# A change to a kernel

A Trainium2 kernel in raw Bass. Each change is traced through the code before it is run; then its result is given, and at the end why.

## The inputs

From the reference program:

~~~python
D_MODEL = 2048
BATCH = 1
SEQ = 256
DEPTH = 2
CHUNK = 64
N_A = DEPTH // 2
N_B = DEPTH - N_A
CONV_WIDTH = 31
SB_HEADS = 16
SB_HEAD_DIM = D_MODEL // SB_HEADS
Q_BLOCK = 128
PEER_HEADS = 8
N_KEYS = 128
N_EXPERTS = N_KEYS * N_KEYS
PEER_TOPK = 16
D_QUERY = 256
D_QHALF = D_QUERY // 2
TOKEN_BLOCK = 128
ALPHA = (2.0 * DEPTH) ** 0.25
DEEPNORM_BETA = (8.0 * DEPTH) ** -0.25
LN_EPS = 1e-5
kernel_name = "yoco_conformer_stickbreaking_peer"
_drawn_inputs = setup_inputs
def setup_inputs(seed: int = 0) -> dict:
    key = jax.random.key(seed)
    ks = jax.random.split(key, 20)
    D = D_MODEL
    f32 = jnp.float32
    nrm = lambda k, shape, scale: jax.random.normal(k, shape, f32) * scale
    return {
        "x": jax.random.normal(ks[0], (BATCH, SEQ, D), f32),
        "conv_w_in": nrm(ks[1], (N_A, D, 2 * D), D ** -0.5),
        "conv_b_in": nrm(ks[2], (N_A, 2 * D), 0.02),
        "conv_w_dw": nrm(ks[3], (N_A, CONV_WIDTH, 1, D), CONV_WIDTH ** -0.5),
        "conv_b_dw": nrm(ks[4], (N_A, D), 0.02),
        "conv_ln_g": 1.0 + nrm(ks[5], (N_A, D), 0.02),
        "conv_ln_b": nrm(ks[6], (N_A, D), 0.02),
        "conv_w_out": nrm(ks[7], (N_A, D, D), D ** -0.5 * DEEPNORM_BETA),
        "conv_b_out": nrm(ks[8], (N_A, D), 0.02),
        "attn_w_kv": jnp.concatenate([
            nrm(ks[9], (D, D), D ** -0.5),
            nrm(ks[10], (D, D), D ** -0.5 * DEEPNORM_BETA)], axis=1),
        "attn_w_q": nrm(ks[11], (N_B, D, D), D ** -0.5),
        "attn_w_o": nrm(ks[12], (N_B, D, D), D ** -0.5 * DEEPNORM_BETA),
        "peer_w_q": nrm(ks[13], (DEPTH, D, PEER_HEADS * D_QUERY), D ** -0.5),
        "peer_sub_keys": nrm(ks[14], (DEPTH, PEER_HEADS, 2, N_KEYS, D_QHALF), D_QHALF ** -0.5),
        "peer_u": nrm(ks[15], (DEPTH, N_EXPERTS, D), D ** -0.5),
        "peer_v": nrm(ks[16], (DEPTH, N_EXPERTS, D), DEEPNORM_BETA),
        "ln_g": 1.0 + nrm(ks[17], (DEPTH, 2, D), 0.02),
        "ln_b": nrm(ks[18], (DEPTH, 2, D), 0.02),
    }
def setup_inputs(seed=0):
    import zlib
    import numpy as np
    out = dict(_drawn_inputs(seed))
    spreads = {}
    factors = {}
    for name, (base, spread) in spreads.items():
        noise = np.random.default_rng([zlib.crc32(name.encode()), seed]).standard_normal(out[name].shape)
        drawn = base * np.exp(spread * noise) if base else spread * noise
        out[name] = __import__('jax').numpy.asarray(drawn.astype(out[name].dtype))
    for name, factor in factors.items():
        out[name] = (out[name] * factor).astype(out[name].dtype)
    return out
~~~

## The kernel

This version passes the check below. Parts that the changes do not touch are left out, as marked.

~~~python
from contextlib import ExitStack
import concourse.bass as bass
from concourse import mybir
F32 = mybir.dt.float32
F32R = mybir.dt.float32r
U32 = mybir.dt.uint32
ALU = mybir.AluOpType
ACT = mybir.ActivationFunctionType
AX_X = mybir.AxisListType.X
P = 128
LN_EPS = 1e-5
TOPK = 16
# ... lines 13 to 26 stand in the diff
LN_HEAD = 9
HEAD_STEPS = 31
# ... lines 29 to 34 left out
def build(nc, x, conv_w_in, conv_b_in, conv_w_dw, conv_b_dw, conv_ln_g, conv_ln_b, conv_w_out, conv_b_out,
          attn_w_kv, attn_w_q, attn_w_o, peer_w_q, peer_sub_keys, peer_u, peer_v, ln_g, ln_b, out):
    _, S, D = x.shape
    KC = D // P
    TB = S // P
# ... lines 40 to 42 left out
    LAYERS, PH, _, NKEY, DQ = peer_sub_keys.shape
# ... lines 44 to 49 left out
    HALF = D // 2
# ... lines 51 to 56 left out
    ALPHA = (2.0 * LAYERS) ** 0.25
# ... lines 58 to 63 left out
    Q = D // 512
    PANELS = 8
    assert TB == 2 and KC == 16 and Q == 4 and NKEY == P and DQ == P and HC == KC
    P_OUT, P_WQ = 2 * PANELS, [3 * PANELS, 8 * PANELS]
    P_K, P_V, P_Q, P_O = 4 * PANELS, 5 * PANELS, 6 * PANELS, 7 * PANELS
# ... lines 69 to 73 left out
    U_OUT, U_WQ = first_half(P_OUT), [first_half(n) for n in P_WQ]
    U_K, U_V, U_Q, U_O = first_half(P_K), first_half(P_V), first_half(P_Q), first_half(P_O)
    TOKEN_MAJOR = (range(U_OUT, U_OUT + HALVES), range(U_V, U_V + HALVES), range(U_O, U_O + HALVES))
    with ExitStack() as ctx:
        def sb(name, shape, dt=F32):
            return ctx.enter_context(nc.sbuf_tensor(name, shape, dt))
        def sem(name):
            return ctx.enter_context(nc.semaphore(name))
        ps = ctx.enter_context(nc.psum_tensor("ps", [P, 8, 512], F32))
        x_tok = sb("x_tok", [P, TB, D])
# ... lines 84 to 91 left out
        ident = sb("ident", [P, P])
        alpha_ident = sb("alpha_ident", [P, P])
        ones = sb("ones", [P, P])
# ... lines 95 to 116 left out
        x_hi = nc.alloc_sbuf_tensor_at("x_hi", [P, KC, S], F32R, offset=x_chan_at)
        x_lo = nc.alloc_sbuf_tensor_at("x_lo", [P, KC, S], F32R, offset=work_at + 4 * 12288)
# ... lines 119 to 128 left out
        more_add = nc.alloc_sbuf_tensor_at("more_add", [P, 2, HALF], F32, offset=x_chan_at + 4 * 2048)
# ... lines 130 to 154 left out
        bias_row = view(11300, D)
# ... lines 156 to 177 left out
        x_loaded, vec_loaded, bias_loaded = sem("x_loaded"), sem("vec_loaded"), sem("bias_loaded")
# ... lines 179 to 182 left out
        g_row = [sem(f"g_row{i}") for i in range(G_RING)]
# ... lines 184 to 186 left out
        xt_ready, xt_taken = sem("xt_ready"), sem("xt_taken")
        first_sum = sem("first_sum")
        bank_sum = sem("bank_sum")
        x_split = sem("x_split")
        conv_split, o_split = sem("conv_split"), sem("o_split")
        w_rounded, w_split = sem("w_rounded"), sem("w_split")
# ... lines 193 to 198 stand in the diff
        shifted, squared = sem("shifted"), sem("squared")
        ln_steps = [sem(f"ln_steps{i}") for i in range(4)]
# ... lines 201 to 222 left out
        mix_ready, mix_taken = sem("mix_ready"), sem("mix_taken")
        x_scaled, dense_sum = sem("x_scaled"), sem("dense_sum")
        act_tick = sem("act_tick")
        v_taken = sem("v_taken")
# ... lines 227 to 260 left out
        def turned_banks(h):
            return ps[:, Q + 2 * h:Q + 2 * h + 2, :].rearrange("p a (b c) -> p (a b) c", c=P)
# ... lines 263 to 269 stand in the diff
            return (LN_STEPS - early_banks(n)) * tb
        def row_done(n, tb, q):
            return norm_at(n, tb) + LN_HEAD - early_banks(n) + q + 1
        def tail_tile(j):
            return work[:, j * HALF:(j + 1) * HALF]
        def tail_weight(j):
            return work[:, TAIL * HALF + j // TB * P:TAIL * HALF + (j // TB + 1) * P]
        def dense_bank(tb, q):
            return Q * tb + q
        def coef_bank(tb):
            return (Q + 2) * tb
        def mix_bank(tb, b):
            return 2 * tb + b
        def add_sum(tb):
            return ps[:, Q * tb:Q * tb + Q // 2, :].rearrange("p a b -> p (a b)")
# ... lines 285 to 288 left out
        def _(sp):
            for tb in range(TB):
                sp.dma_start(x_tok[:, tb, :], x[0, tb * P:(tb + 1) * P, :]).then_inc(x_loaded, 16)
            def by_columns(w):
                return w.rearrange("(c p) n -> p c n", p=P)
            def load_chan(w, n, col):
                sp.dma_start(panel_chan(n % RING), by_columns(w)[:, :, col:col + 256]).then_inc(panel[n % RING], 16)
            def load_rows(n):
                if n and n % 2 == 0:
                    sp.wait_ge(ln_steps[n - 1], norm_at(n - 1, TB))
                for i, w in enumerate((ln_g, ln_b)):
                    sp.dma_start(ln_rows[:, i, :], w[n // 2, n % 2:n % 2 + 1, :].partition_broadcast(P)) \
                      .then_inc(rows_loaded, 16)
            def load_keys(layer):
                sp.dma_start(sk_raw, peer_sub_keys[layer].rearrange("h c k d -> k (h c) d")).then_inc(sk_loaded, 16)
# ... lines 304 to 306 left out
            sp.dma_start(vec_raw[0:NB_IN, :], conv_b_in.rearrange("l (r p) -> (l r) p", p=P)).then_inc(vec_loaded, 16)
            for i, w in enumerate((conv_b_dw, conv_ln_g, conv_ln_b)):
                at = NB_IN + i * KC
                sp.dma_start(vec_raw[at:at + KC, :], w.rearrange("l (r p) -> (l r) p", p=P)).then_inc(vec_loaded, 16)
# ... lines 311 to 317 stand in the diff
            with sp.Fori(1, 2 * PANELS // RING) as i:
                for s in range(RING):
                    sp.wait_ge(proj, 2 * RING * i + (2 * s - 2 * RING + (2 if s % 2 else 3)))
                    sp.dma_start(panel_chan(s), by_columns(w_in)[:, :, bass.ds(i * 512 + ((s % 2) * D + (s // 2) * 256), 256)]) \
                      .then_inc(panel[s], 16)
            def load_split(w, n, p, token_major=False, col=0):
                local = n - P_OUT
                if local < 2:
                    sp.wait_ge(proj, IN_HALVES - 5 + local)
                elif n >= P_K + 2 or n < P_K:
                    sp.wait_ge(w_split, 2 * (local - 1))
# ... lines 329 to 332 left out
                sp.dma_start(to, src).then_inc(panel[local % 2], 16)
# ... lines 334 to 339 left out
            def load_v(layer):
                rows = peer_v[layer]
                full = NKEY // D_RING - 1
                sp.wait_ge(u_used, (layer * TB * GROUPS + 1) * ND + 1)
                sp.wait_ge(u_turned, (layer * TB * GROUPS + 1) * 2 * NT + 2)
                with sp.Fori(0, full) as i:
                    for k in range(D_RING):
                        sp.wait_ge(d_used, i * D_RING + (layer * NKEY + k + 1))
                        sp.dma_start(all_v[:, k, :], rows[bass.ds(i * (D_RING * P) + k * P, P), HALF:D]).then_inc(v_all[k], 16)
                sp.wait_ge(mix_taken, 2 + BATCHES * TB * (layer + 1))
# ... lines 350 to 375 left out
            for tb in range(TB):
                for half in range(2):
                    sp.wait_ge(ln_steps[3], row_done(3, tb, 2 * half + 1))
                    cols = slice(half * (D // 2), (half + 1) * (D // 2))
# ... lines 380 to 382 left out
        def _(pool):
# ... lines 384 to 397 left out
            def split_half(u):
                pool.wait_ge(w_rounded, u + 1)
                pool.wait_ge(proj, buffer_free(u))
                whole = u in TOKEN_MAJOR[0]
                for q in range(Q):
                    part = slice(q * 512, (q + 1) * 512) if whole else (slice(None), slice(q * Q, (q + 1) * Q))
                    last = pool.tensor_tensor(out=half_as(w_lo, u)[:, part] if whole else half_as(w_lo, u)[:, part[1], :],
                                              in0=raw_half(u)[:, part] if whole else raw_half(u)[:, part[1], :],
                                              in1=(half_as(w_hi, u)[:, part] if whole else half_as(w_hi, u)[:, part[1], :]).bitcast(F32),
                                              op=ALU.subtract)
                last.then_inc(w_split, 1)
            for layer in range(LAYERS):
# ... lines 410 to 437 left out
                for u in range(HALVES):
# ... lines 439 to 444 left out
                    if u == HALVES - 2:
                        pool.wait_ge(w_split, U_WQ[layer] + HALVES - 2)
                        for s in range(2, 4):
                            issue(first_tile(s), 0, s, first_row(s))
                pool.wait_ge(w_split, U_WQ[layer] + HALVES)
# ... lines 450 to 463 left out
                per = G_RING // TB
                opened = OPEN_GATHERS // G_RING
                copied = layer * (TB * GROUPS + V_COPIES) + TB * GROUPS - opened
                def gather_add(n):
                    pool.wait_ge(g_used, layer * ADDS + n + 1)
# ... lines 469 to 475 stand in the diff
                pool.wait_ge(slot_taken, layer * TB + 2)
                for r in range(ROUNDS):
                    for m in range(SETS // 2, SETS):
                        n = r * SETS + m
                        pool.wait_ge(set_made, layer * ROUNDS * SETS + n + 1)
# ... lines 481 to 486 stand in the diff
                    gather_add(n)
# ... lines 488 to 497 left out
                with pool.Fori(opened // 2, LOOP_ADDS // (2 * G_RING)) as i:
                    for half in range(2):
                        gather_adds(half, bass.ds(i * (2 * per) + half * per, per), per, i * 2 + (copied + half + 1),
                                    i * (2 * G_RING) + (layer * ADDS + half * G_RING + 1))
# ... lines 502 to 509 left out
                if layer == 0:
                    pool.wait_ge(w_split, U_K)
# ... lines 512 to 514 left out
        def _(pe):
# ... lines 516 to 519 left out
            def turn_x(n):
                for tb in range(TB):
                    if n == 0 and tb == 0:
                        pe.wait_ge(x_loaded, 16 * TB)
                    for j in range(KC // 4):
                        if n:
                            pe.wait_ge(ln_steps[n - 1], row_done(n - 1, tb, j))
                        for c in range(4):
                            mm = pe.transpose(ps[:, Q * tb + j, c * P:(c + 1) * P],
                                              x_tok[:, tb, (4 * j + c) * P:(4 * j + c + 1) * P], ident[:, :])
                        mm.then_inc(xt_ready, 1)
# ... lines 531 to 552 stand in the diff
                                           skip_group_check=True)
                    return mm
                for k in range(KC):
                    pe.wait_ge(w_split, u0 + k + 1)
                    ready(k)
                    mm = multiply(k, 0)
                    if k < KC - 2:
                        multiply(k, 1).then_inc(proj, 1)
                mm.then_inc(first_sum, 1)
                for k in range(KC - 2, KC):
                    multiply(k, 1).then_inc(proj, 1)
            def residual(tb, q):
                return pe.matmul(ps[:, Q * tb + q, :], alpha_ident[:, :], x_tok[:, tb, q * 512:(q + 1) * 512],
# ... lines 566 to 575 stand in the diff
                    panel_now = 2 * (bank // 2) + kind
                    if bank % 2 == 0:
# ... lines 578 to 592 left out
            pe.transpose(ps[:, 6, 0:nv], vec_raw[0:nv, :], ident[0:nv, 0:nv]).then_inc(vec_t, 1)
            RT = W * KC // 4
            for r in range(4):
                mm = pe.transpose(ps[:, 7, r * RT:(r + 1) * RT], taps_raw[0:RT, r, :], ident[0:RT, 0:RT])
            mm.then_inc(vec_t, 1)
            for bank in range(1, 4):
                hidden_bank(0, bank)
            hidden(1, 2)
            pe.wait_ge(conv_steps, tap_at(PILOT))
            pe.wait_ge(vec_taken, 2)
            for k in range(PILOT):
# ... lines 604 to 615 stand in the diff
                mm = pe.matmul(ps[:, 7, 0:S], mean_ones, conv[:, n, :], start=(n == 0), stop=(n == KC - 1), skip_group_check=True)
                if n == KC - 1:
                    mm.then_inc(ch_stat, 1)
                pe.wait_ge(squared, n + 1)
# ... lines 620 to 628 stand in the diff
                pe.wait_ge(sk_loaded, 16 * (layer + 1))
                for j in range(HC // 4):
                    pe.wait_ge(x_split, 16 * layer + j + 1)
# ... lines 632 to 638 stand in the diff
                        for m in range(2):
# ... lines 640 to 646 stand in the diff
                            for tb in range(TB):
                                mm = pe.matmul(ps[:, j, S + tb * P:S + (tb + 1) * P], q_now[:, j, tb * P:(tb + 1) * P],
# ... lines 649 to 652 left out
                def turn_numbers():
                    pe.wait_ge(route[layer], part_at(1, 1) + PART_INDEX)
                    for tb in range(TB):
                        for c in range(2):
                            mm = pe.transpose(ps[:, tb, c * P:(c + 1) * P], row_e[:, tb, c, :], ident[:, :])
                        mm.then_inc(numbers_ready, 1)
                def turn_coef(tb):
                    pe.wait_ge(numbers_taken, (layer + 1) * TB)
                    pe.wait_ge(coef_done, layer * TB + tb + 1)
                    pe.transpose(ps[:, coef_bank(tb), 0:P], coef[:, tb, :], ident[:, :]).then_inc(slot_ready, 1)
# ... lines 663 to 725 left out
                for tb in range(TB):
                    for q in range(Q // 2):
                        mm = residual(tb, q)
                    mm.then_inc(x_scaled, 1)
# ... lines 730 to 749 left out
                pe.wait_ge(g_used, G_RING + layer * ADDS + TILES - TAIL)
                for j in range(0, TAIL, TB):
                    pe.wait_ge(tail_diag, layer * (TAIL // TB) + j // TB + 1)
                    pe.wait_ge(tail_row[j], (layer + 1) * 16)
                    for q in range(Q // 2):
                        mm = pe.matmul(ps[:, q, :], tail_weight(j), tail_tile(j)[:, q * 512:(q + 1) * 512],
                                       start=False, stop=True, skip_group_check=True)
# ... lines 757 to 770 stand in the diff
                    multiply_chan(U_Q + h, 6 + h % 2)
                if t == HEADS - 1:
                    pe.wait_ge(chunk_taken, 8 + 48)
                    for b in (6, 7):
                        residual(b // Q, b % Q)
                if 0 <= t + 1 < HEADS:
                    h = t + 1
                    pe.wait_ge(chunk_taken, 8 + 32 + h + 1)
# ... lines 779 to 782 left out
                if 0 <= t - 3:
# ... lines 784 to 790 left out
                    pe.matmul(ps[:, b, P:S], v_tok[:, 1, h * P:(h + 1) * P], att[:, h % 5, S:AW],
                              start=False, stop=True, skip_group_check=True).then_inc(o_ready, 1)
                if 0 <= t - 1 < HEADS:
# ... lines 794 to 798 left out
                    pe.matmul(ps[:, b, 0:S], tri[:, :], soft[:, h % 3, 0:S], start=True, stop=False, skip_group_check=True)
                    pe.matmul(ps[:, b, P:S], ones[:, :], soft[:, h % 3, S:AW], start=False, stop=True, skip_group_check=True)
                    pe.matmul(ps[:, b, S:AW], tri[:, :], soft[:, h % 3, S:AW], start=True, stop=True,
                              skip_group_check=True).then_inc(rest_ready, 1)
            for b in range(6):
                if b == 4:
                    pe.wait_ge(o_split, HEADS)
                residual(b // Q, b % Q)
            split_tok(U_O, o_hi, o_lo, lambda k: None, True)
            peer(1)
        @block.scalar
        def _(act):
            act.sem_inc(chunk_taken, 8)
# ... lines 812 to 826 stand in the diff
                act.activation(v[:, 1:2], v[:, 0:1], ACT.Sqrt).then_inc(ln_act[n], 1)
            def round_half(u):
# ... lines 829 to 832 left out
                act.activation(half_as(w_hi, u), raw_half(u), ACT.Copy).then_inc(w_rounded, 1)
            def exp_of(layer, tb, half):
# ... lines 835 to 841 stand in the diff
            act.activation(taps[:, :], ps[:, 7, 0:W * KC], ACT.Copy).then_inc(vec_taken, 1)
            act.wait_ge(vec_taken, 2)
            def gate_bias(at):
                return vec[:, bass.ds(at, 1)] if not isinstance(at, int) else vec[:, at:at + 1]
            def gate_of(i, b):
                act.wait_ge(proj, i * 8 + (2 * b + 2))
                act.sem_inc(act_tick, 1)
                act.wait_ge(glu_done, i * 4 + (b + 3))
# ... lines 850 to 853 left out
                act.wait_ge(shifted, k + count)
                act.activation(squares[:, k:k + count, :], conv[:, k:k + count, :], ACT.Square).then_inc(squared, count)
# ... lines 856 to 871 stand in the diff
            act.wait_ge(ch_steps, 4)
            act.activation(ch_rstd[:, 1, :], ch_rstd[:, 0, :], ACT.Sqrt).then_inc(ch_act, 1)
            act.preload_act_table(ACT.Silu)
            def swish(k):
# ... lines 876 to 879 left out
                act.activation(x_hi[:, k, :], conv[:, k, :], ACT.Copy).then_inc(ch_act, 1)
            for k in range(4):
                swish(k)
            for u in range(2, HALVES):
                round_half(U_OUT + u)
                if u + 2 < KC:
                    swish(u + 2)
            def peer(layer):
# ... lines 888 to 895 stand in the diff
                                   ACT.Copy).then_inc(sk_taken, 1)
                for c in range(0, HC, 2):
                    for m in range(c, c + 2):
# ... lines 899 to 901 left out
                        act.activation(q_now[:, m % 8, :], ps[:, m % 8, 0:S], ACT.Copy).then_inc(chunk_taken, 1)
                        if m + 2 < HALVES:
                            round_half(U_WQ[layer] + m + 2)
                    for m in range(c, c + 2):
                        act.wait_ge(score_ready, HC * layer + m + 1)
                        act.activation(score[:, :, m * NKEY:(m + 1) * NKEY],
                                       ps[:, m % 8, S:2 * S].rearrange("p (t k) -> p t k", t=TB), ACT.Copy).then_inc(score_taken, 1)
# ... lines 909 to 920 left out
                def take_coef(tb):
                    act.wait_ge(slot_ready, layer * TB + tb + 1)
                    act.activation(by_slot[:, tb, 2, :], ps[:, coef_bank(tb), 0:P], ACT.Copy).then_inc(slot_taken, 1)
                def take_pair(i, step, off, b):
                    act.wait_ge(mix_ready, i * (2 * step) + (layer * BATCHES + 2 * off + b + 1))
                    act.activation(mix[0][:, :, bass.ds(i * (2 * BATCH * step) + (2 * off + b) * BATCH, BATCH)],
                                   ps[:, mix_bank(0, b), :].rearrange("p (k a) -> p a k", k=BATCH), ACT.Copy).then_inc(mix_taken, 1)
# ... lines 928 to 985 left out
                act.activation(ps[:, 7, 0:P], iota_f[:, :], ACT.Copy).then_inc(iota_copied, 1)
# ... lines 987 to 1008 left out
                for j in range(0, TAIL, TB):
                    slot = (TILES - TAIL + j) // TB
# ... lines 1011 to 1021 stand in the diff
                if c < U_V:
                    act.wait_ge(proj, IN_HALVES + c + 1)
# ... lines 1024 to 1031 stand in the diff
            for t in range(-1, HEADS + 3):
                if t + 3 < HEADS + 2:
                    round_half(U_Q + t + 3)
                if t + 1 < HEADS:
                    h = t + 1
                    act.wait_ge(proj, IN_HALVES + U_Q + h + 1)
                    act.activation(q_t[:, h, :], ps[:, 6 + h % 2, 0:S], ACT.Copy, scale=SCALE).then_inc(chunk_taken, 1)
# ... lines 1039 to 1042 left out
                if 0 <= t - 3:
                    h = t - 3
                    act.wait_ge(o_ready, h + 1)
                    act.activation(o_hi[:, h, :], ps[:, 4 + h % 2, 0:S], ACT.Copy).then_inc(o_copied, 1)
# ... lines 1047 to 1052 left out
                if t + 1 < HEADS:
# ... lines 1054 to 1057 left out
                    act.activation(att[:, h % 5, :], ps[:, h % 2, 0:AW], ACT.Copy).then_inc(z_copied, 1)
# ... lines 1059 to 1062 left out
        def _(dve):
            dve.sem_inc(u_used, ND)
            dve.sem_inc(h_taken, NT)
# ... lines 1066 to 1071 stand in the diff
                return vec[:, bass.ds(at, 1)] if not isinstance(at, int) else vec[:, at:at + 1]
            def gated(i, b, to):
                dve.wait_ge(sig_ready, i * 4 + (b + 1))
                dve.scalar_tensor_tensor(out=to, in0=ps[:, b, 0:S], scalar=column(i * 4 + b),
                                         in1=sig[:, b % 2, :], op0=ALU.add, op1=ALU.mult).then_inc(glu_done, 1)
# ... lines 1077 to 1081 left out
            def chunk_taps(i, b, at, with_pilot):
# ... lines 1083 to 1085 left out
                dve.wait_ge(glu_done, i * 4 + (4 + b + 1))
                dve.tensor_scalar(acc_c[:, e, 0, :], pad[:, 0:S], tap_c[:, e, 0:1],
                                  column(i * 4 + (NB_IN + b)), ALU.mult, ALU.add).then_inc(conv_steps, 1)
                if with_pilot:
                    dve.scalar_tensor_tensor(out=acc_c[:, e, 1, :], in0=pad[:, 1:1 + S], scalar=tap_c[:, e, 1:2],
                                             in1=pilot, op0=ALU.mult, op1=ALU.subtract).then_inc(conv_steps, 1)
                else:
                    dve.tensor_scalar(acc_c[:, e, 1, :], pad[:, 1:1 + S], tap_c[:, e, 1:2], None, ALU.mult).then_inc(conv_steps, 1)
                for w in range(2, W):
                    dve.wait_ge(conv_steps, at + w)
                    dve.scalar_tensor_tensor(out=acc_c[:, e, w % 2, :], in0=pad[:, w:w + S], scalar=tap_c[:, e, w:w + 1],
                                             in1=acc_c[:, e, w % 2, :], op0=ALU.mult, op1=ALU.add).then_inc(conv_steps, 1)
# ... lines 1098 to 1121 left out
            for q in range(2):
                c = conv[:, 4 * q:4 * q + 4, :]
                dve.tensor_tensor(out=c, in0=c, in1=pilot.unsqueeze(1).to_broadcast([P, 4, S]), op=ALU.subtract).then_inc(shifted, 4)
            convolve_last()
            def split_half(u):
                dve.wait_ge(w_rounded, u + 1)
# ... lines 1128 to 1135 stand in the diff
            dve.tensor_tensor(out=ch_msq, in0=ch_mean, in1=ch_mean, op=ALU.mult).then_inc(ch_steps, 1)
            dve.wait_ge(ch_steps, 3)
            dve.wait_ge(ch_stat, 3)
            dve.scalar_tensor_tensor(out=ch_rstd[:, 0, :], in0=ps[:, 6, 0:S], scalar=LN_EPS, in1=ch_msq,
                                     op0=ALU.add, op1=ALU.subtract).then_inc(ch_steps, 1)
            def centre(q):
                c = conv[:, 4 * q:4 * q + 4, :]
                dve.tensor_tensor(out=c, in0=c, in1=ch_mean.unsqueeze(1).to_broadcast([P, 4, S]), op=ALU.subtract).then_inc(ch_steps, 1)
            def divide(q):
                dve.wait_ge(ch_steps, CH_DIVIDED[q] - 1)
                c = conv[:, 4 * q:4 * q + 4, :]
                dve.tensor_tensor(out=c, in0=c, in1=ch_rstd[:, 0:1, :].to_broadcast([P, 4, S]), op=ALU.mult).then_inc(ch_steps, 1)
# ... lines 1148 to 1153 left out
            def conv_low(k):
                dve.wait_ge(ch_act, 2 * k + 3)
                dve.tensor_tensor(out=conv_lo[:, k, :], in0=conv[:, k, :], in1=x_hi[:, k, :].bitcast(F32),
                                  op=ALU.subtract).then_inc(conv_split, 1)
# ... lines 1158 to 1164 stand in the diff
                divide(q)
            for u in range(2, HALVES):
# ... lines 1167 to 1173 stand in the diff
                    wait_bank(q)
                    dve.bn_stats(stats[:, tb, q, :], ps[:, Q * tb + q, :]).then_inc(ln_steps[n], 1)
                if taken:
                    dve.wait_ge(dense_stats, (n // 2 + 1) * TB * taken)
                dve.wait_ge(ln_steps[n], at + 4)
# ... lines 1179 to 1184 stand in the diff
                    of = ps[:, Q * tb + 2 * c:Q * tb + 2 * c + 2, :].rearrange("p a b -> p (a b)")
                    dve.scalar_tensor_tensor(out=of, in0=of, scalar=mv[:, tb, 0:1], in1=ln_rows[:, 0, cols],
                                             op0=ALU.subtract, op1=ALU.mult).then_inc(ln_steps[n], 1)
                dve.wait_ge(ln_act[n], tb + 1)
                dve.reciprocal(lnv[:, tb, 2:3], lnv[:, tb, 1:2]).then_inc(ln_steps[n], 1)
                dve.wait_ge(ln_steps[n], at + LN_HEAD)
                for q in range(Q):
                    cols = slice(q * 512, (q + 1) * 512)
                    dve.scalar_tensor_tensor(out=x_tok[:, tb, cols], in0=ps[:, Q * tb + q, :], scalar=lnv[:, tb, 2:3],
                                             in1=ln_rows[:, 1, cols], op0=ALU.mult, op1=ALU.add).then_inc(ln_steps[n], 1)
# ... lines 1195 to 1240 left out
            def part_key(layer, tb, half, c):
# ... lines 1242 to 1247 left out
                dve.tensor_tensor(out=hot_s, in0=row_f[:, c, slots].unsqueeze(2).to_broadcast([P, HS, TOPK]),
                                  in1=iota_f[:, 0:TOPK].unsqueeze(1).to_broadcast([P, HS, TOPK]), op=ALU.is_equal).then_inc(done, 1)
                dve.wait_ge(done, at + 1)
                dve.tensor_tensor(out=hot_hk, in0=hot_hk, in1=keys[:, :, c, :].unsqueeze(2).to_broadcast([P, HH, TOPK, TOPK]),
                                  op=ALU.mult).then_inc(done, 1)
                dve.wait_ge(done, at + 2)
                dve.tensor_reduce(row_e[:, tb, c, slots], hot_s, AX_X, ALU.add).then_inc(done, 1)
                dve.wait_ge(done, at + 3)
            def part_index(layer, tb, half):
                done = route[layer]
                at = part_at(tb, half)
                heads, slots = slice(half * HH, (half + 1) * HH), slice(half * HS, (half + 1) * HS)
                dve.scalar_tensor_tensor(out=row_f[:, 0, slots], in0=row_e[:, tb, 0, slots], scalar=float(NKEY), in1=row_e[:, tb, 1, slots],
                                         op0=ALU.mult, op1=ALU.add).then_inc(done, 1)
                dve.wait_ge(done, at + 13)
                dve.tensor_scalar(index[:, tb, slots], row_f[:, 0, slots], float(layer * NEXP), None, ALU.add).then_inc(done, 1)
                dve.tensor_scalar(index_v[:, tb, slots], row_f[:, 0, slots], 2.0, float(2 * layer * NEXP), ALU.mult, ALU.add).then_inc(done, 1)
                dve.wait_ge(route_exp, 2 * TB * layer + 2 * tb + half + 1)
                dve.tensor_reduce(gsum[:, 0, heads], logits[:, heads, :], AX_X, ALU.add).then_inc(done, 1)
                dve.wait_ge(done, at + 16)
                dve.reciprocal(gsum[:, 1, heads], gsum[:, 0, heads]).then_inc(done, 1)
                dve.wait_ge(done, at + 17)
# ... lines 1270 to 1278 stand in the diff
                                      in1=x_hi[part].bitcast(F32), op=ALU.subtract).then_inc(x_split, 1)
            def peer(layer):
                def sublayer_sum(tb, q):
                    if q < Q - 1:
                        dve.wait_ge(bank_sum, ((Q - 1) * TB) * 2 * layer + (Q - 1) * tb + q + 1)
                    elif tb == 0:
                        dve.wait_ge(first_sum, 2 * layer + 1)
                    else:
                        dve.wait_ge(proj, 2 * P_WQ[layer])
                def mixer_sum(tb, q):
                    if q == 0 and tb == 0:
# ... lines 1290 to 1298 stand in the diff
                                             op0=ALU.mult, op1=ALU.mult, accum_out=coef[:, tb, slot]).then_inc(u_used, 1)
                def take_dot(tb, e, steps, slot):
                    dve.wait_ge(h_steps, steps)
                    block = ps[:, 2 + e, 0:P]
                    dve.scalar_tensor_tensor(out=block, in0=block, scalar=1.0, in1=ident[:, :],
                                             op0=ALU.mult, op1=ALU.mult, accum_out=coef[:, tb, slot]).then_inc(h_taken, 1)
# ... lines 1305 to 1325 left out
                def weights(tb):
                    dve.wait_ge(gelu_done, layer * TB + tb + 1)
                    dve.tensor_tensor(out=coef[:, tb, :], in0=coef[:, tb, :], in1=gate[:, tb, :], op=ALU.mult).then_inc(coef_done, 1)
                def add(landed_in, tile, tb, n, slot):
# ... lines 1330 to 1410 left out
                for n in range(ROUNDS):
                    if n:
                        mask_round(n)
                    else:
                        dve.wait_ge(x_scaled, (layer + 1) * TB)
# ... lines 1416 to 1418 left out
                with dve.Fori(0, turns) as i:
                    for m in range(G_RING):
                        n = FIRST_ADDS + m
                        k = n % G_RING
                        add(g_row[k], add_tile(k), n % TB,
                            (i * 16 + (layer * uses[k] + n // G_RING + 1) * 16, i * G_RING + (G_RING + layer * ADDS + n - 1)),
                            bass.ds(i * (G_RING // TB) + n // TB, 1))
                for n in range(FIRST_ADDS + turns * G_RING, TILES - TAIL):
                    ring_add(n)
                dve.wait_ge(d_used, D_RING + (layer + 1) * NKEY)
                for tb in range(TB):
                    for q in range(Q // 2, Q):
                        dve.bn_stats(stats[:, tb, q, :], ps[:, Q * tb + q, :]).then_inc(dense_stats, 1)
                for j in range(1, TAIL, TB):
# ... lines 1433 to 1442 stand in the diff
            for t in range(-1, HEADS + 3):
                if t + 3 < HEADS + 2:
                    split_half(U_Q + t + 3)
# ... lines 1446 to 1450 left out
                if 0 <= t < HEADS:
# ... lines 1452 to 1456 left out
                    dve.scalar_tensor_tensor(out=soft[:, h % 3, :], in0=z, scalar=-1.0, in1=z,
                                             op0=ALU.mult, op1=ALU.max).then_inc(z_abs, 1)
                if 0 <= t - 1 < HEADS:
# ... lines 1460 to 1462 left out
                    dve.scalar_tensor_tensor(out=s, in0=att[:, h % 5, :], scalar=0.0, in1=s,
                                             op0=ALU.max, op1=ALU.add).then_inc(z_soft, 1)
                    dve.wait_ge(z_soft, 2 * h + 1)
                    diagonal = s.rearrange("p (a b) -> p a b", b=P)[:, 0:3:2, :]
                    dve.tensor_tensor(out=diagonal, in0=diagonal, in1=causal[:, :].unsqueeze(1).to_broadcast([P, 2, P]),
                                      op=ALU.mult).then_inc(z_soft, 1)
# ... lines 1469 to 1499 left out
~~~

## The check

Each version is built for the chip and then run in the instruction-level simulator with its race detector on. The run must end, and the outputs must be finite and agree with the reference within bounds. A version can fail by a data race, a semaphore race, a deadlock, NaN or inf, wrong values, a read of memory that it has not written, or a refusal by the build. The simulator fills memory that was never written with NaN and refuses most reads of bytes that still belong to an earlier tile. The race detector takes semaphore waits and drains, with what follows from them, as order. Queue order serves between TensorE's matmuls and transposes, except in the row-tile case below; on another engine it does not order a compute instruction's write after an earlier compute instruction's read, whatever the distance. It also counts as data races, when nothing orders them, two engines on one PSUM bank and 32-partition quadrant, reads included; two matmuls from different row tiles of one tiling mode into one bank and quadrant; and two Pool instructions in which different Q7 cores both read or both write the same 16 partitions, the cores being counted from each operand's start partition. A wait on an engine's compute instruction covers its earlier compute instructions. Most reads of SBUF or PSUM bytes last written under another tensor's name are refused, padding included.

## Change 1, to the kernel above

~~~diff
--- before.py
+++ after.py
@@ -13,14 +13,14 @@
 RING = 4
 U_RING = 8
 TURNED = (1, 5)
-G_RING = 6
+G_RING = 10
 D_RING = 4
 BATCH = 4
 SETS = 4
 PAIR = 2
 FIRST_ADDS = 10
 TAIL = 12
-OPEN_GATHERS = 24
+OPEN_GATHERS = 20
 DOUBLE = 2
 OPEN_TILES = 2
 LN_STEPS = 13
@@ -193,6 +193,7 @@
         proj = sem("proj")
         chunk_taken = sem("chunk_taken")
         sig_ready = sem("sig_ready")
+        x_biased, res_placed = sem("x_biased"), sem("res_placed")
         glu_done = sem("glu_done")
         conv_steps = sem("conv_steps")
         ch_stat, ch_steps, ch_act = sem("ch_stat"), sem("ch_steps"), sem("ch_act")
@@ -263,7 +264,9 @@
         def add_tile(k):
             if k < 4:
                 return work[:, 16384 + k * HALF:16384 + (k + 1) * HALF]
-            return more_add[:, k - 4, :]
+            if k < 6:
+                return more_add[:, k - 4, :]
+            return x_tok[:, (k - 6) // 2, (k % 2) * HALF:(k % 2 + 1) * HALF]
         def early_banks(n):
             return Q // 2 if n % 2 else 0
         def norm_at(n, tb):
@@ -311,7 +314,7 @@
             taps_by_row = conv_w_dw.rearrange("l w o (c p) -> (l w o c) p", p=P)
             RT = W * KC // 4
             sp.dma_start(taps_raw[0:RT, :, :], taps_by_row.rearrange("(r q) p -> q r p", q=RT)).then_inc(vec_loaded, 16)
-            sp.dma_start(bias_row[0:1, :], conv_b_out).then_inc(bias_loaded, 16)
+            sp.dma_start(bias_row, conv_b_out[0:1, :].partition_broadcast(P)).then_inc(bias_loaded, 16)
             for n in range(RING // 2, RING):
                 load_chan(w_in, n, (n % 2) * D + (n // 2) * 256)
             load_keys(0)
@@ -469,7 +472,7 @@
                     pool.indirect_dma_start(
                         add_tile(n % G_RING), None, v_tab,
                         bass.IndirectOffsetOnAxis(ap=index_v[:, n % TB, n // TB:n // TB + 1], axis=0)).then_inc(g_row[n % G_RING], 16)
-                for n in range(G_RING):
+                for n in range(6):
                     if n == 2:
                         pool.wait_ge(h_steps, 2 + 2 * NT * GROUPS * TB * (layer + 1))
                     gather_add(n)
@@ -481,6 +484,10 @@
                         pool.tensor_tensor(out=hot_set[:, m, 0, :, :], in0=hot_set[:, m, 0, :, :],
                                            in1=by_slot[:, 1, 2, n * PAIR:(n + 1) * PAIR].unsqueeze(2).to_broadcast([P, PAIR, P]),
                                            op=ALU.mult).then_inc(set_weighed_pool, 1)
+                    if r == 0:
+                        pool.wait_ge(x_scaled, (layer + 1) * TB)
+                        for k in range(6, G_RING):
+                            gather_add(k)
                     if r < FIRST_ADDS:
                         gather_add(G_RING + r)
                 for n in range(G_RING + FIRST_ADDS, OPEN_GATHERS):
@@ -531,22 +538,26 @@
             def passes(k, u, hi, lo, cols, x_cols):
                 for w, xx in ((w_hi, hi), (w_hi, lo), (w_lo, hi)):
                     yield half_as(w, u)[:, k, cols] if cols is not None else half_as(w, u), xx[:, k, x_cols]
-            def multiply_chan(u, j):
+            def multiply_chan(u, j, split_from=None):
                 for k in range(KC):
+                    if split_from is not None and k % 4 == 0:
+                        pe.wait_ge(x_split, split_from + k // 4 + 1)
                     for t, (w, xx) in enumerate(passes(k, u, x_hi, x_lo, slice(0, P), slice(0, S))):
                         mm = pe.matmul(ps[:, j, 0:S], w, xx, start=(k == 0 and t == 0), stop=(k == KC - 1 and t == 2))
                 mm.then_inc(proj, 1)
-            def split_chan(u0, taken0):
+            def split_chan(u0, taken0, split_from):
                 with pe.Fori(0, HALVES // 8) as i:
                     for j in range(8):
                         pe.wait_ge(w_split, i * 8 + (u0 + j + 1))
                         pe.wait_ge(chunk_taken, i * 8 + (taken0 + j + 1))
-                        multiply_chan(u0 + j, j)
-            def split_tok(u0, hi, lo, ready, add):
+                        multiply_chan(u0 + j, j, None if j else split_from)
+            def split_tok(u0, hi, lo, ready, add, bank_free=None):
                 def multiply(k, tb):
                     for q in range(Q):
                         if k == KC - 1 and q:
                             mm.then_inc(bank_sum, 1)
+                        if k == 0 and bank_free is not None:
+                            bank_free(Q * tb + q)
                         for t, (w, xx) in enumerate(passes(k, u0 + k, hi, lo, None, slice(tb * P, (tb + 1) * P))):
                             mm = pe.matmul(ps[:, Q * tb + q, :], xx, w[:, q * 512:(q + 1) * 512],
                                            start=(not add and k == 0 and t == 0), stop=(k == KC - 1 and t == 2),
@@ -566,10 +577,9 @@
                                  start=True, stop=True, skip_group_check=True)
             pe.wait_ge(consts, 9)
             turn_x(0)
-            def residual_bias(tb, q):
-                residual(tb, q)
-                pe.matmul(ps[:, Q * tb + q, :], ones[0:1, :], bias_row[0:1, q * 512:(q + 1) * 512],
-                          start=False, stop=True, skip_group_check=True)
+            def biased(tb, q):
+                pe.matmul(ps[:, Q * tb + q, :], ident[:, :], x_tok[:, tb, q * 512:(q + 1) * 512],
+                          start=True, stop=True, skip_group_check=True)
             def hidden_bank(i, bank):
                 pe.wait_ge(glu_done, i * 4 + (bank + 1))
                 for kind in range(2):
@@ -604,12 +614,6 @@
                 mm = pe.matmul(ps[:, 7, 0:S], pilot_ones, conv[:, k, :], start=(k == 0), stop=(k == PILOT - 1))
             mm.then_inc(ch_stat, 1)
             hidden(2, 4)
-            pe.wait_ge(bias_loaded, 16)
-            for q in range(Q):
-                pe.wait_ge(glu_done, 4 + KC - Q + q + 1)
-                residual_bias(0, q)
-            for q in range(Q // 2):
-                residual_bias(1, q)
             pe.wait_ge(ch_steps, 1)
             for n in range(KC):
                 pe.wait_ge(shifted, n + 1)
@@ -620,9 +624,11 @@
                 mm = pe.matmul(ps[:, 6, 0:S], mean_ones, squares[:, n, :], start=(n == 0), stop=(n == KC - 1), skip_group_check=True)
             mm.then_inc(ch_stat, 1)
             pe.wait_ge(ch_steps, 2)
-            residual_bias(1, 3)
+            pe.wait_ge(x_biased, 2 * TB)
+            biased(1, 3)
             pe.wait_ge(ch_steps, 4)
-            residual_bias(1, 2)
+            biased(1, 2)
+            pe.wait_ge(res_placed, 6)
             split_tok(U_OUT, x_hi, conv_lo, lambda k: pe.wait_ge(conv_split, k + 1), True)
             def peer(layer):
                 turn_x(1 + 2 * layer)
@@ -632,7 +638,6 @@
                     for c in range(4):
                         mm = pe.transpose(ps[:, j, c * P:(c + 1) * P], sk_raw[:, 4 * j + c, :], ident[:, :])
                     mm.then_inc(sk_ready, 1)
-                pe.wait_ge(x_split, 16 * layer + 8)
                 pe.wait_ge(sk_taken, 4 * (layer + 1))
                 with pe.Fori(0, PANELS // RING) as i:
                     for s in range(RING):
@@ -640,7 +645,7 @@
                             j = 2 * s + m
                             pe.wait_ge(w_split, i * 8 + (U_WQ[layer] + j + 1))
                             pe.wait_ge(score_taken, i * 8 + (HC * layer + j + 1))
-                            multiply_chan(U_WQ[layer] + j, j)
+                            multiply_chan(U_WQ[layer] + j, j, None if j else 16 * layer + Q)
                         for m in range(2):
                             j = 2 * s + m
                             pe.wait_ge(chunk_taken, i * 8 + (8 + 48 * layer + j + 1))
@@ -757,14 +762,12 @@
                 mm.then_inc(tail_sum, 1)
             peer(0)
             turn_x(2)
-            pe.wait_ge(x_split, 16)
-            split_chan(U_K, 16)
-            pe.wait_ge(chunk_taken, 8 + 32)
-            split_tok(U_V, x_hi, x_lo, lambda k: None, False)
-            pe.wait_ge(v_taken, 8)
+            split_chan(U_K, 16, 8 + Q)
+            split_tok(U_V, x_hi, x_lo, lambda k: None, False, lambda b: pe.wait_ge(chunk_taken, 8 + 16 + 8 + b + 1))
             for t in range(-2, HEADS + 3):
                 if t + 2 < HEADS:
                     h = t + 2
+                    pe.wait_ge(v_taken, Q + h + 1 if h < 2 else 8)
                     pe.wait_ge(w_split, U_Q + h + 1)
                     if h >= 2:
                         pe.wait_ge(chunk_taken, 8 + 32 + h - 1)
@@ -812,15 +815,15 @@
             act.sem_inc(mix_taken, 2)
             act.sem_inc(u_taken, 2)
             act.sem_inc(score_taken, 8)
-            def take_x(n):
-                for b in range(8):
-                    tb, j = b // Q, b % Q
+            def take_x(n, tb):
+                for j in range(Q):
+                    b = Q * tb + j
                     act.wait_ge(xt_ready, 8 * n + b + 1)
                     to = x_hi if n else x_chan
                     act.activation(to[:, 4 * j:4 * j + 4, tb * P:(tb + 1) * P],
                                    ps[:, b, :].rearrange("p (a b) -> p a b", a=4), ACT.Copy).then_inc(xt_taken, 1)
             def norm(n, tb):
-                if tb == 0 or n % 2:
+                if tb == 0:
                     act.preload_act_table(ACT.Sqrt)
                 v = lnv[:, tb, :]
                 act.wait_ge(ln_steps[n], norm_at(n, tb) + 6 - early_banks(n))
@@ -835,7 +838,8 @@
                 act.wait_ge(route[layer], part_at(tb, half) + PART_LOGITS)
                 part = logits[:, half * (PH // 2):(half + 1) * (PH // 2), :]
                 act.activation(part, part, ACT.Exp).then_inc(route_exp, 1)
-            take_x(0)
+            take_x(0, 0)
+            take_x(0, 1)
             act.wait_ge(vec_t, 1)
             act.activation(vec[:, :], ps[:, 6, 0:NB_IN + 3 * KC], ACT.Copy).then_inc(vec_taken, 1)
             act.wait_ge(vec_t, 2)
@@ -856,16 +860,26 @@
             with act.Fori(0, KC // 4 - 1) as i:
                 for b in range(4):
                     gate_of(i, b)
+            def place_residual(tb, q):
+                act.wait_ge(x_biased, 2 * tb + q // 2 + 1)
+                act.activation(ps[:, Q * tb + q, :], x_tok[:, tb, q * 512:(q + 1) * 512], ACT.Copy).then_inc(res_placed, 1)
             for q in range(2):
                 square(4 * q, 4)
+            for q in range(2):
+                place_residual(1, q)
             for b in range(4):
                 gate_of(KC // 4 - 1, b)
+                if b:
+                    act.wait_ge(glu_done, KC + b)
+                    place_residual(0, b - 1)
                 if b == 0:
                     square(KC - 8, 1)
                     square(KC - 7, 1)
                 square(KC - 6 + b, 1)
             for u in range(2):
                 round_half(U_OUT + u)
+            act.wait_ge(glu_done, KC + 4)
+            place_residual(0, 3)
             for k in range(KC - 2, KC):
                 square(k, 1)
             act.preload_act_table(ACT.Sqrt)
@@ -888,8 +902,9 @@
                 norm(2 * layer, 0)
                 for u in range(2):
                     round_half(U_WQ[layer] + u)
+                take_x(1 + 2 * layer, 0)
                 norm(2 * layer, 1)
-                take_x(1 + 2 * layer)
+                take_x(1 + 2 * layer, 1)
                 for j in range(4):
                     act.wait_ge(sk_ready, 4 * layer + j + 1)
                     act.activation(sk_t[:, 4 * j:4 * j + 4, :], ps[:, j, :].rearrange("p (a b) -> p a b", a=4),
@@ -1011,11 +1026,12 @@
                     act.activation(tail_weight(j), ident[:, :], ACT.Copy, scale=coef[:, 0, slot:slot + 1]).then_inc(tail_diag, 1)
                 norm(2 * layer + 1, 0)
                 if layer == 0:
+                    take_x(2, 0)
                     for u in range(2):
                         round_half(U_K + u)
                 norm(2 * layer + 1, 1)
             peer(0)
-            take_x(2)
+            take_x(2, 1)
             for u in range(U_K + 2, U_Q + 2):
                 round_half(u)
                 c = u - 2
@@ -1024,8 +1040,8 @@
                     act.activation(k_t[:, c - U_K, :], ps[:, c % 8, 0:S], ACT.Copy).then_inc(chunk_taken, 1)
                 elif c == U_Q - 1:
                     act.wait_ge(first_sum, 2)
-                    for b in range(8):
-                        if b == Q:
+                    for b in (0, 1, 2, 3, 6, 7, 4, 5):
+                        if b == 6:
                             act.wait_ge(proj, 2 * P_Q)
                         act.activation(v_tok[:, b // Q, (b % Q) * 512:(b % Q + 1) * 512], ps[:, b, :], ACT.Copy).then_inc(v_taken, 1)
             act.preload_act_table_set("natural_log_exp_and_others")
@@ -1066,6 +1082,13 @@
             dve.sem_inc(g_used, G_RING)
             dve.sem_inc(glu_done, 4)
             dve.memset(hpad[:, :, 0:PAD], 0.0).then_inc(conv_steps, 2 * CHUNK_STEPS)
+            dve.wait_ge(bias_loaded, 16)
+            dve.wait_ge(xt_ready, KC // 4 * TB)
+            for tb in range(TB):
+                for c in range(2):
+                    cols = slice(c * HALF, (c + 1) * HALF)
+                    dve.scalar_tensor_tensor(out=x_tok[:, tb, cols], in0=x_tok[:, tb, cols], scalar=ALPHA,
+                                             in1=bias_row[:, cols], op0=ALU.mult, op1=ALU.add).then_inc(x_biased, 1)
             dve.wait_ge(vec_taken, 2)
             taps_by = taps[:, :].rearrange("p (w c) -> p w c", c=KC)
             def column(at):
@@ -1128,8 +1151,7 @@
                 dve.wait_ge(proj, buffer_free(u))
                 dve.tensor_tensor(out=half_as(w_lo, u), in0=raw_half(u), in1=half_as(w_hi, u).bitcast(F32),
                                   op=ALU.subtract).then_inc(w_split, 1)
-            for u in range(2):
-                split_half(U_OUT + u)
+            split_half(U_OUT)
             dve.wait_ge(ch_stat, 2)
             dve.tensor_copy(ch_mean, ps[:, 7, 0:S]).then_inc(ch_steps, 1)
             dve.wait_ge(ch_steps, 2)
@@ -1158,7 +1180,9 @@
             centre(1)
             conv_low(0)
             divide(1)
-            for k in range(1, 4):
+            conv_low(1)
+            split_half(U_OUT + 1)
+            for k in range(2, 4):
                 conv_low(k)
             for q in range(2, 4):
                 centre(q)
@@ -1167,7 +1191,7 @@
                 split_half(U_OUT + u)
                 if u + 2 < KC:
                     conv_low(u + 2)
-            def norm(n, tb, wait_bank):
+            def norm(n, tb, wait_bank, between=None):
                 taken = early_banks(n)
                 at = norm_at(n, tb) - taken
                 for q in range(Q - taken):
@@ -1179,6 +1203,8 @@
                 dve.bn_aggr(mv[:, tb, :], stats[:, tb, :, :]).then_inc(ln_steps[n], 1)
                 dve.wait_ge(ln_steps[n], at + 5)
                 dve.tensor_scalar(lnv[:, tb, 0:1], mv[:, tb, 1:2], LN_EPS, None, ALU.add).then_inc(ln_steps[n], 1)
+                if between is not None:
+                    between()
                 dve.wait_ge(rows_loaded, 32 * (n + 1))
                 for c in range(2):
                     cols = slice(c * HALF, (c + 1) * HALF)
@@ -1270,9 +1296,9 @@
                 dve.tensor_tensor(out=gate[:, tb, slots].rearrange("p (h k) -> p h k", k=TOPK), in0=logits[:, heads, :],
                                   in1=gsum[:, 1, heads].unsqueeze(2).to_broadcast([P, HH, TOPK]), op=ALU.mult).then_inc(done, 1)
                 dve.wait_ge(done, at + 18)
-            def x_low(n):
-                for b in range(8):
-                    tb, j = b // Q, b % Q
+            def x_low(n, tb):
+                for j in range(Q):
+                    b = Q * tb + j
                     dve.wait_ge(xt_taken, 8 * n + b + 1)
                     part = (slice(None), slice(4 * j, 4 * j + 4), slice(tb * P, (tb + 1) * P))
                     dve.tensor_tensor(out=x_lo[part], in0=ps[:, b, :].rearrange("p (a b) -> p a b", a=4),
@@ -1290,9 +1316,9 @@
                         dve.wait_ge(tail_sum, layer + 1)
                     elif q == 0:
                         dve.wait_ge(g_used, G_RING + (layer + 1) * ADDS)
-                for tb in range(TB):
-                    norm(2 * layer, tb, lambda q: sublayer_sum(tb, q))
-                x_low(1 + 2 * layer)
+                norm(2 * layer, 0, lambda q: sublayer_sum(0, q))
+                norm(2 * layer, 1, lambda q: sublayer_sum(1, q), lambda: x_low(1 + 2 * layer, 0))
+                x_low(1 + 2 * layer, 1)
                 def dot(tb, tile, landed_in, landed_at, slot):
                     dve.wait_ge(landed_in, landed_at)
                     dve.scalar_tensor_tensor(out=tile, in0=tile, scalar=1.0, in1=x_tok[:, tb, :],
@@ -1433,10 +1459,13 @@
                     n = TILES - TAIL + j
                     add(tail_row[j], tail_tile(j), 1, ((layer + 1) * 16, G_RING + layer * ADDS + TILES - TAIL + j // TB),
                         slice(n // TB, n // TB + 1))
-                for tb in range(TB):
-                    norm(2 * layer + 1, tb, lambda q: mixer_sum(tb, q))
+                norm(2 * layer + 1, 0, lambda q: mixer_sum(0, q))
+                if layer == 0:
+                    norm(1, 1, lambda q: mixer_sum(1, q), lambda: x_low(2, 0))
+                    x_low(2, 1)
+                else:
+                    norm(2 * layer + 1, 1, lambda q: mixer_sum(1, q))
             peer(0)
-            x_low(2)
             dve.wait_ge(w_split, U_K + 2)
             for u in range(U_K + 2, U_Q + 2):
                 split_half(u)
~~~

### Trace

1. Hunks in order.
   - Constants: `G_RING` 6→10, `OPEN_GATHERS` 24→20.
   - New semaphores `x_biased`, `res_placed`.
   - `add_tile(k)`: k=6..9 now lie in `x_tok`.
   - SP: `bias_row` is loaded on 128 partitions.
   - Pool: six opening gathers, then 6..9 after `x_scaled`.
   - PE: `multiply_chan`/`split_chan` gain `x_split` waits, and `split_tok` gains `bank_free`. `residual_bias` is removed, `biased` is added for banks 7 and 6, and there is a wait on `res_placed` 6.
   - PE: per-bank waits before U_V, and `v_taken` per bank before the Q chunks.
   - ACT: `take_x` is split by tb. `place_residual` copies `x_tok` into PSUM banks 4, 5, 0, 1, 2, 3. The table preload and V copy order change.
   - DVE: `x_tok = ALPHA*x + bias`. `split_half(U_OUT+1)` moves, `norm` gains `between`, and `x_low` is split by tb.

2. Ring counts. `g_used` starts at G_RING=10. Gather n waits for `layer*ADDS+n+1`. For n=6..9 that is 7..10, already met. For n=10 it is 11, meaning add 0 is done, and slot 0 is free. In the Fori, n=20i+10·half waits for `layer*ADDS+20i+10*half+1`, the same rule. `opened`=2 and the loop starts at 1, so n=20 follows OPEN_GATHERS=20, and `range(20, 20)` is empty. In layer 1, gather 9 needs ADDS+10, which is all of layer 0. The counts close. `LOOP_ADDS`, `V_COPIES` and `uses` are left out.

3. Do the new tiles overlay a live `x_tok`? k=6,7 map to tb 0, lower and upper half; k=8,9 map to tb 1. The gathers wait for `x_scaled`, whose matmuls are `residual(tb, q)` for q=0,1 only, reading columns 0..1023. An upper-half residual for banks 2, 3, 6, 7 must be read somewhere in lines 663 to 725 or 730 to 749, which are left out. If it stands after `x_scaled`, tiles 7 and 9 would destroy its operand. This stays open. The dot products read `x_tok` before the coefficients exist, so they are earlier.

4. Bias on DVE. `dve.wait_ge(xt_ready, KC // 4 * TB)` is 8, so all `turn_x(0)` transposes have finished reading `x_tok`. `bias_loaded` 16 covers the one DMA. The in-place write raises `x_biased` to 1..4. ACT waits for `2 * tb + q // 2 + 1`: bank 4 needs 3, bank 0 needs 1, bank 2 needs 2. Each matches the half it reads. PE waits for 4. Both SBUF inputs start at partition 0, so the operands are legal.

5. Bank handover for banks 0..3. `glu_done` starts at 4; after the last `gated` of bank b-1 it is 4+12+b = KC+b. ACT waits `KC + b`, then writes bank b-1; for bank 3 it waits KC+4. ACT's own earlier gate read is ordered through `sig_ready`→DVE→`glu_done`. Banks 4 and 5 were read by ACT in `take_x(0, 1)`; `xt_taken` gates the projections, and ACT has since waited on `proj`. No other engine appears on 4 or 5. The six copies give `res_placed` 6, which PE awaits. Ordering closes.

6. Does the accumulation see the ACT-written residual? `split_tok(U_OUT, ..., True)` has `start=(not add and ...)`, so start is false for every matmul. The Trainium skill on PSUM says that ScalarE writes neither set nor clear the written bits, and a matmul without the first flag adds where the bit is set and overwrites where it is clear. So the bits left by earlier TensorE instructions decide.

7. Bits of banks 4 and 5 (tb=1, q=0,1). The last printed TensorE writers are the four transposes of `turn_x(0)`: `ps[:, Q * tb + j, c * P:(c + 1) * P]`, c=0..3. The skill describes packed transposes as each carrying the first flag, which clears the whole 2 KiB bank and then sets only its own columns. After c=3, columns 384..511 are set and 0..383 are clear.
   Is there a later full-bank writer? Hidden projections use banks 0..3 (`gated` reads `ps[:, b, 0:S]`, b=0..3). The vector and tap transposes use 6 and 7, the pilot and statistics use 7 and 6. The deleted `residual_bias(1, q)` was the writer whose `start=True` matmul over 512 columns set every bit. Nothing replaces it on 4 and 5.

8. Consequence. `multiply(0, 1)` at q=0, t=0 writes bank 4 with start false. Columns 0..383 have clear bits, so the product overwrites `ALPHA*x + bias`; the following passes add onto the product alone. Columns 384..511 keep the residual. The same happens in bank 5. Tokens 128..255 lose the residual in model columns 0..383 and 512..895. Those values are finite, and x has unit scale with ALPHA = 4**0.25 ≈ 1.41, so the first layer norm receives plainly different rows.

9. Bits of banks 0..3. Each holds two 256-column projections (`0:S` and the gate). The matmul lines and flags are left out. If each kind opens with the first flag, the second clears the bits of the first, and those columns lose their residual too. Banks 6 and 7 are safe: `biased` is an identity matmul with `start=True` over 512 columns, issued after `ch_steps` 2 and 4.

10. `take_x` and `x_low` by token block. ACT's `take_x(n, 0)` writes only columns 0:P of `x_hi` and follows the transposes, which follow `split_tok` in PE order; matmuls complete in order. DVE's `between` comes after the `lnv` step that ACT's `norm(n, 1)` needs, and ACT takes block 0 before that norm, so there is no cycle. For n=2, `more_add` overlaps `x_hi` channels 8..15, but block 0 is transposed only after `norm(1, 0)` rows, which follow all adds on DVE.

11. `x_split` offsets. Layer 0 needs 4+1..4 = 5..8; K needs 8+4+1..4 = 13..16; layer 1 needs 21..24. These are the block 1 parts, and block 0 comes earlier.

12. U_V handover. After `peer(0)`, `chunk_taken` is 24, and K chunk 8+b raises it to 33+b. `bank_free(b)` waits for 8+16+8+b+1 = 33+b, which matches. V copies run 0,1,2,3,6,7,4,5; Q chunks 0 and 1 use banks 6 and 7 and wait for `v_taken` 5 and 6. `b == 6` carries the `proj` wait for block 1. Later chunks wait for 8. These close.

13. Moved split. `split_half(U_OUT + 1)` follows `conv_low(1)`. That needs `ch_act` 5 from swish, which does not need this split. PE merely waits longer at k=1. Dropping the Sqrt preload for tb=1 leaves only Copy work between the two norms, so it affects no value.

14. Weighing. Orderings and counters close wherever they are printed. The fault met first, on every schedule, is the residual placed by ACT in banks 4 and 5 under clear written bits. The possible losses in banks 0..3 and the upper-half `x_tok` overlay would also be wrong values. No NaN arises, because every byte involved was written. The forecast is finite but wrong output.

Verdict before the run: it gives wrong values (chance of passing: 22 in 100).

### Result

The version failed with a data race.

~~~text
RaceCondition: Single-core race (core 0)
READ(x_tok) without proper synchronization with prior op WRITE(x_tok) that updates g_row7 to 32, but this READ only waited on g_row7 >= 16. The prior op is SDMA packets on SWDGE queue 0 (qPoolDynamic) engines 0,1,2,3,4,5,6,7,8,9,10,11,12,13,14,15 (#273 on engine 0).
Prior Instruction I-1272 :  PL DMACopy out=[dt.float32@x_tok_set+1024:[[4096, 128], [1, 1024]]] in=[dt.float32@in_peer_v_set:[[1024, 65536], [1, 1024]], dt.uint32@index_v_set+136:[[256, 128], [1, 1]], R[Pool_last_index_1270]] queue=qPoolDynamic mode=Copy oob_is_err=True cce_op=AluOpType.bypass single_packet=False ant_dge_precooked=False  update:S[g_row7]+=16
Current Instruction I-4966 :  PE Matmult wait:S[mix_taken]>=66 out=[dt.float32@ps_set+1024:[[4096, 128], [1, 512]]] in=[dt.float32@x_tok_set+1024:[[4096, 128], [1, 512]], dt.float32@alpha_ident_set:[[128, 128], [1, 128]]] start_tensor_calc=True stop_tensor_calc=True tile_size=(128, 128) tile_position=(0, 0) 
~~~

## Trying a fix

Step 3's open overlay: gather 17 raises `g_row7` to 32 at `x_tok_set+1024`, tile 7; the bank 2 residual waits `mix_taken>=66`, not for `x_scaled`. Tile 9 repeats it. Only lower halves are free: eight slots. `OPEN_GATHERS` must be a multiple of 16, at least 18: 32.

~~~diff
--- before.py
+++ after.py
@@ -14,5 +14,5 @@
 U_RING = 8
 TURNED = (1, 5)
-G_RING = 10
+G_RING = 8
 D_RING = 4
 BATCH = 4
@@ -21,5 +21,5 @@
 FIRST_ADDS = 10
 TAIL = 12
-OPEN_GATHERS = 20
+OPEN_GATHERS = 32
 DOUBLE = 2
 OPEN_TILES = 2
@@ -267,5 +267,5 @@
             if k < 6:
                 return more_add[:, k - 4, :]
-            return x_tok[:, (k - 6) // 2, (k % 2) * HALF:(k % 2 + 1) * HALF]
+            return x_tok[:, k - 6, 0:HALF]
         def early_banks(n):
             return Q // 2 if n % 2 else 0
~~~

Gathers 6 and 7 then overwrite only columns 0 to 1023, whose residual readers raise `x_scaled`; the upper halves stay intact. The opening issues 18 to 31 and the loop starts at gather 32. `V_COPIES`, `uses` and `LOOP_ADDS` are left out, so the counts likely follow. The larger risk is step 7: `res_placed` data in PSUM under cleared written bits would give wrong values, which the race would have hidden. Chance of passing: 42 in 100.

The patched version gave wrong values.

~~~text
output 0 (1, 256, 2048): relative error 7.362e-01 (under 2e-2 is asked for); farthest at (0, 83, 736): 0.20250940322875977 for 5.5044097900390625
~~~

### A second try, on top of the first

The race is gone; the wrong values it hid show now: relative error 7.362e-01, farthest at (0, 83, 736). Steps 6 to 8 hold. `split_tok(U_OUT, ...)` passes `add` True, so no matmul starts its bank, and `place_residual` is a ScalarE write, which sets no written bit. In banks 4 and 5 the last of four packed transposes likely leaves only columns 384 to 511 set. In banks 0 to 3 the second 256-column projection likely clears the first one's bits. Feature 736 is column 224 of bank 1, which fits, though later layers mix errors. A repair must have TensorE write all 512 columns with the first flag. `biased` does this for banks 6 and 7. Extending it to the six others, after `x_biased` and the `glu_done` handover, keeps the bias on VectorE and makes `res_placed` needless.

~~~diff
--- before.py
+++ after.py
@@ -194,5 +194,5 @@
         chunk_taken = sem("chunk_taken")
         sig_ready = sem("sig_ready")
-        x_biased, res_placed = sem("x_biased"), sem("res_placed")
+        x_biased = sem("x_biased")
         glu_done = sem("glu_done")
         conv_steps = sem("conv_steps")
@@ -615,4 +615,10 @@
             mm.then_inc(ch_stat, 1)
             hidden(2, 4)
+            pe.wait_ge(x_biased, 2 * TB)
+            for q in range(Q):
+                pe.wait_ge(glu_done, 4 + KC - Q + q + 1)
+                biased(0, q)
+            for q in range(Q // 2):
+                biased(1, q)
             pe.wait_ge(ch_steps, 1)
             for n in range(KC):
@@ -625,9 +631,7 @@
             mm.then_inc(ch_stat, 1)
             pe.wait_ge(ch_steps, 2)
-            pe.wait_ge(x_biased, 2 * TB)
             biased(1, 3)
             pe.wait_ge(ch_steps, 4)
             biased(1, 2)
-            pe.wait_ge(res_placed, 6)
             split_tok(U_OUT, x_hi, conv_lo, lambda k: pe.wait_ge(conv_split, k + 1), True)
             def peer(layer):
@@ -861,16 +865,8 @@
                 for b in range(4):
                     gate_of(i, b)
-            def place_residual(tb, q):
-                act.wait_ge(x_biased, 2 * tb + q // 2 + 1)
-                act.activation(ps[:, Q * tb + q, :], x_tok[:, tb, q * 512:(q + 1) * 512], ACT.Copy).then_inc(res_placed, 1)
             for q in range(2):
                 square(4 * q, 4)
-            for q in range(2):
-                place_residual(1, q)
             for b in range(4):
                 gate_of(KC // 4 - 1, b)
-                if b:
-                    act.wait_ge(glu_done, KC + b)
-                    place_residual(0, b - 1)
                 if b == 0:
                     square(KC - 8, 1)
@@ -879,6 +875,4 @@
             for u in range(2):
                 round_half(U_OUT + u)
-            act.wait_ge(glu_done, KC + 4)
-            place_residual(0, 3)
             for k in range(KC - 2, KC):
                 square(k, 1)
~~~

Every bank of `split_tok(U_OUT, ...)` then holds `ALPHA*x + bias` under set bits, so the products add to it. The new matmuls stand where `residual_bias` stood, with the same `glu_done` waits, and `x_biased` is raised early on VectorE, so no cycle is expected. The remaining risk is another wrong value behind this one, such as a left-out count that depends on `G_RING` or `OPEN_GATHERS`. Chance of passing: 80 in 100.

The patched version passed the check.

The last run shows that the two patches together cure both faults in the simulator; a chip run was not made. Banks 0 to 3 and banks 4 and 5 were mended together, so banks 4 and 5 are not proven alone, and the flags behind both stay guesses: the projections' matmuls stand in left-out lines, and the flags that `pe.transpose` sets are not printed. Given up are two ring slots and ScalarE's residual placement. The second try's "A repair must" is too strict: the matmuls would also add to ScalarE's copies if earlier TensorE writes had left the bits of all 512 columns set.

## Why change 1 failed

The message's rule decides the race: a matmul's read and a gather's write of the same bytes need waits or drains that order one after the other. Before the change no ring slot lay in `x_tok`. On a chip the residual would multiply expert rows instead of x (not run).

The second fault rests on the Trainium skill's page on PSUM: only TensorE changes the written bits. `residual_bias` had set them before ScalarE's copies replaced it.

The trace in hindsight. Step 3 reached the place, "tiles 7 and 9 would destroy its operand", then left it open, and step 14 filed it as wrong values.

Printed code could nearly close it. Pool's rounds around `x_scaled` weigh `by_slot[:, 1, 2, ...]`, so they serve token block 1, whose `mix_bank(1, b)` is bank 2 or 3. DVE waits for `x_scaled` at round 0. Residuals that start banks 2 and 3 for the dense sum would have to follow those mixes, while the ring kept refilling slot 7.

Step 14's "met first, on every schedule" was wrong: the check reported the race.

Steps 6 to 8 named the second fault, and step 9 raised it for banks 0 to 3. The first try's run ended with wrong values, and the patched version, with `biased` in those six banks, passed. That bears out the fault, though not each bank by itself.

To carry over. When a ring of DMA landing slots is extended into a live tensor, list every reader that still needs the old contents of each slot's exact columns. Then check that the waits before the first DMA into the slot cover all of them, not those of one half alone. When another engine takes over seeding a PSUM bank that matmuls without the first flag are to add to, check also that the earlier TensorE writes left the bits of all the seeded columns set.
